# A change to a kernel

A Trainium2 kernel in raw Bass. Each change is traced through the code before it is run; then its result is given, and at the end why.

## The inputs

From the reference program:

~~~python
D_MODEL = 1024
BATCH = 1
SEQ = 512
DEPTH = 1
CHUNK = 64
N_FOX_HEADS = 8
N_SB_HEADS = 8
HEAD_DIM = D_MODEL // (N_FOX_HEADS + N_SB_HEADS)
FOX_WIDTH = N_FOX_HEADS * HEAD_DIM
SB_WIDTH = N_SB_HEADS * HEAD_DIM
MIX_WIDTH = FOX_WIDTH + SB_WIDTH
PROJ_DIM = 3 * FOX_WIDTH + N_FOX_HEADS + 3 * SB_WIDTH
Q_BLOCK = 128
N_EXPERTS = 32
TOP_K = 4
D_FF = D_MODEL
SWIGLU_LIMIT = 7.0
SWIGLU_ALPHA = 1.702
MOE_BLOCK = 128
RMS_EPS = 1e-5
kernel_name = "hymba_fox_stickbreaking_moe_block"
_drawn_inputs = setup_inputs
def setup_inputs(seed: int = 0) -> dict:
    key = jax.random.key(seed)
    ks = jax.random.split(key, 16)
    nrm = jax.random.normal
    L = DEPTH
    x = nrm(ks[0], (BATCH, SEQ, D_MODEL), jnp.float32)
    norm1_g = 1.0 + 0.02 * nrm(ks[1], (L, D_MODEL), jnp.float32)
    w_in = nrm(ks[2], (L, D_MODEL, PROJ_DIM), jnp.float32) * D_MODEL ** -0.5
    b_f = jnp.linspace(1.0, 5.0, N_FOX_HEADS, dtype=jnp.float32)[None, :] + 0.1 * nrm(ks[3], (L, N_FOX_HEADS), jnp.float32)
    g_fox = 1.0 + 0.02 * nrm(ks[4], (L, FOX_WIDTH), jnp.float32)
    g_sb = 1.0 + 0.02 * nrm(ks[5], (L, SB_WIDTH), jnp.float32)
    w_out = nrm(ks[6], (L, MIX_WIDTH, D_MODEL), jnp.float32) * MIX_WIDTH ** -0.5
    norm2_g = 1.0 + 0.02 * nrm(ks[7], (L, D_MODEL), jnp.float32)
    w_router = nrm(ks[8], (L, D_MODEL, N_EXPERTS), jnp.float32) * D_MODEL ** -0.5
    b_router = 0.01 * nrm(ks[9], (L, N_EXPERTS), jnp.float32)
    w1 = nrm(ks[10], (L, N_EXPERTS, D_MODEL, 2 * D_FF), jnp.float32) * D_MODEL ** -0.5
    b1 = 0.01 * nrm(ks[11], (L, N_EXPERTS, 2 * D_FF), jnp.float32)
    w2 = nrm(ks[12], (L, N_EXPERTS, D_FF, D_MODEL), jnp.float32) * D_FF ** -0.5
    b2 = 0.01 * nrm(ks[13], (L, N_EXPERTS, D_MODEL), jnp.float32)
    norm_f_g = 1.0 + 0.02 * nrm(ks[14], (D_MODEL,), jnp.float32)
    return {"x": x, "norm1_g": norm1_g, "w_in": w_in, "b_f": b_f, "g_fox": g_fox,
            "g_sb": g_sb, "w_out": w_out, "norm2_g": norm2_g, "w_router": w_router,
            "b_router": b_router, "w1": w1, "b1": b1, "w2": w2, "b2": b2,
            "norm_f_g": norm_f_g}
def setup_inputs(seed=0):
    import zlib
    import numpy as np
    out = dict(_drawn_inputs(seed))
    spreads = {}
    factors = {'b1': 8.0, 'b2': 8.0, 'norm_f_g': 2.876}
    for name, (base, spread) in spreads.items():
        noise = np.random.default_rng([zlib.crc32(name.encode()), seed]).standard_normal(out[name].shape)
        drawn = base * np.exp(spread * noise) if base else spread * noise
        out[name] = __import__('jax').numpy.asarray(drawn.astype(out[name].dtype))
    for name, factor in factors.items():
        out[name] = (out[name] * factor).astype(out[name].dtype)
    return out
~~~

## The kernel

This version passes the check below. Parts that the changes do not touch are left out, as marked.

~~~python
import concourse.bass as bass
from concourse import mybir
from contextlib import ExitStack
F32 = mybir.dt.float32
F32R = mybir.dt.float32r
BF16 = mybir.dt.bfloat16
I32 = mybir.dt.int32
U32 = mybir.dt.uint32
ACT = mybir.ActivationFunctionType
ALU = mybir.AluOpType
AX = mybir.AxisListType
P = 128
D = 1024
KT = D // P
S = 512
# ... lines 16 to 19 left out
E = 32
TOPK = 4
EPS = 1e-5
LIMIT = 7.0
ALPHA = 1.702
MASKED = -1e30
BANK = 512
# ... lines 27 to 29 left out
STAGES = 4
# ... lines 31 to 33 left out
OVER = S * TOPK // P - 1
ITEMS = E + OVER
TILES = 24
GROUPS = ((0, 1), (2,), (3,))
W_IN_LOADS, W_OUT_LOADS = 12, 4
W_IN_PIECES, W_OUT_PIECES = TILES, KT
MOE0 = W_IN_PIECES + W_OUT_PIECES
OPROJ_PIECES = W_OUT_PIECES
W1P, W2P = 2 * KT, KT
AWAY = float(S)
WIDE = OVER + 1
FIN = (0, 2, 6, 4)
# ... lines 46 to 77 left out
def build(nc, x, norm1_g, w_in, b_f, g_fox, g_sb, w_out, norm2_g, w_router, b_router, w1, b1, w2, b2,
# ... lines 79 to 83 left out
    with ExitStack() as ctx:
        def sb(name, shape, dt=F32):
            return ctx.enter_context(nc.sbuf_tensor(name, shape, dt))
        def sem(name):
            return ctx.enter_context(nc.semaphore(name))
# ... lines 89 to 96 left out
        act_at = nc.sbuf_base - 8 * KT * S
        qk = sb("qk", [P, 16, S])
# ... lines 99 to 108 left out
        before = sb("before", [P, P], BF16)
# ... lines 110 to 114 left out
        wtab = sb("wtab", [P, ITEMS])
# ... lines 116 to 122 left out
        def over(name, shape, dt, at):
            return nc.alloc_sbuf_tensor_at(name, shape, dt, offset=at)[:]
        def in_slot(name, shape, dt, z, first=0):
            return over(name, shape, dt, ring_at + 4 * (z * SLOT + first))
# ... lines 127 to 130 left out
        xT_hi = act_hi[:, 0:D].rearrange("p (k s) -> p k s", k=KT)
        xT_lo = act_lo[:, 0:D].rearrange("p (k s) -> p k s", k=KT)
# ... lines 133 to 139 left out
        sel_raw = in_slot("sel_raw", [P, NH, P], F32, 0)
        pt_hi = in_slot("pt_hi", [P, 2, 13, P], F32R, 0)
        pt_lo = in_slot("pt_lo", [P, 2, 13, P], F32R, 0, 26 * P)
        f_sum = in_slot("f_sum", [P, S], F32, 3, 1024)
        f_neg = in_slot("f_neg", [P, S], F32, 3, 1536)
        av_hi = in_slot("av_hi", [P, 2, 2, BANK], F32R, 4)
        av_lo = in_slot("av_lo", [P, 2, 2, BANK], F32R, 5)
        wf_hi = in_slot("wf_hi", [P, KT, P], F32R, 6)
        g1b = in_slot("g1b", [P, D], F32, 4, 1024)
        wf_lo = in_slot("wf_lo", [P, KT, P], F32R, 6, 1024)
        sqjunk = in_slot("sqjunk", [P, D], F32, 5, 1024)
        fox_hi = in_slot("fox_hi", [P, 4, S], F32R, 4)
        fox_lo = in_slot("fox_lo", [P, 4, S], F32R, 5)
        stick_hi = in_slot("stick_hi", [P, 4, S], F32R, 6)
        stick_lo = in_slot("stick_lo", [P, 4, S], F32R, 7)
        xs_all = in_slot("xs_all", [P, TT, D], F32, 6)
        xs = [xs_all[:, t, :] for t in range(TT)]
        q_hi = over("q_hi", [P, 2, S], F32R, qk_at)
        q_lo = over("q_lo", [P, 2, S], F32R, qk_at + 4096)
        k_hi = over("k_hi", [P, 2, S], F32R, qk_at + 8192)
        k_lo = over("k_lo", [P, 2, S], F32R, qk_at + 12288)
        v_hi = over("v_hi", [P, 2, TT, P], F32R, qk_at + 16384)
        v_lo = over("v_lo", [P, 2, TT, P], F32R, qk_at + 20480)
        vT = over("vT", [P, S], F32, qk_at + 24576)
        c_all = over("c_all", [P, S], F32R, qk_at + 26624)
        sel8 = over("sel8", [P, NH, P], F32R, qk_at + 28672)
        pbuf = over("pbuf", [P, 2, 2, BANK], F32, room_at)
        tri_raw = over("tri_raw", [P, P], F32, room_at)
        one_raw = over("one_raw", [P, P], F32, room_at + 512)
        f_max = over("f_max", [P, S], F32, room_at + 8192)
        bias1 = over("bias1", [P, D], F32R, room_at)
        wdT = over("wdT", [P, S], F32R, room_at + 4096)
        sel1 = over("sel1", [P, P], F32R, room_at + 6144)
        onehot = over("onehot", [P, S], F32R, room_at + 7168)
        sq_sum = [f_sum, f_neg]
        sq_new = f_max
        qk2 = qk[:].rearrange("p (a b) t -> p a (b t)", b=2)
        x2 = [ring[:, 10 * SLOT + t * D:10 * SLOT + (t + 1) * D] for t in range(TT)]
        tn = [qk2[:, i, :] for i in (0, 1, 4, 5)]
        tT = [slot(6 + h).rearrange("p (k t) -> p k t", k=4) for h in range(2)]
# ... lines 180 to 192 stand in the diff
        dense_all = over("dense_all", [P, D], F32, act_at + 4 * 3 * D)
        dense_k = dense_all[:, 0:512].rearrange("p (a e) -> p a e", e=E)
        dense = dense_all[:, 512:512 + 3 * TT * E].rearrange("p (t r e) -> p t r e", r=3, e=E)
        y_hi = act_hi[:, 2 * D:3 * D]
        y_lo = act_lo[:, 2 * D:3 * D]
        g2b = slot(8)[:, 0:D]
        small = slot(8)[:, D:2 * D]
# ... lines 200 to 205 left out
        rt = qk[:, 12:16, :].rearrange("p a t -> p (a t)")
# ... lines 207 to 209 left out
        oh = part(0, 512).rearrange("p (a e) -> p a e", e=E)
# ... lines 211 to 224 left out
        w_lo = part(916, 16)
        pick = part(952, 256).rearrange("p (a e) -> p a e", e=E)
        none = part(1976, 16)
        eidx = part(1992, OVER)
        zpair = [ctx.enter_context(nc.psum_tensor(f"zpair{i}", [P, 2, BANK], F32)) for i in range(2)]
        bank = [zpair[i // 2][:, i % 2, :] for i in range(4)]
        bank += [ctx.enter_context(nc.psum_tensor(f"bank{i}", [P, BANK], F32))[:] for i in range(4, 8)]
# ... lines 232 to 242 left out
        row1 = cols[:, 76:92]
# ... lines 244 to 271 left out
        r2_ready = sem("r2_ready")
        x2_out, tn_out = sem("x2_out"), sem("tn_out")
        x2_turned, tT_copied, logits_done, x2_gained = (sem(n) for n in ("x2_turned", "tT_copied", "logits_done", "x2_gained"))
# ... lines 275 to 280 stand in the diff
        b2_in, b2_hi, b2_lo = sem("b2_in"), sem("b2_hi"), sem("b2_lo")
        dense_r, dense_mm, wdT_hi, wdT_lo = sem("dense_ready"), sem("dense_mm"), sem("wdT_hi"), sem("wdT_lo")
        last_hi, last_col, last_lo_out, onehot_r = sem("last_hi"), sem("last_col"), sem("last_lo_out"), sem("onehot_ready")
        fin_mm, fin_added = sem("fin_mm"), sem("fin_added")
        gath_zero = sem("gath_zero")
        idx_copied, gathered, x_turned, xT_hi_r, xT_lo_r = (sem(n) for n in ("idx_copied", "gathered", "x_turned", "xT_hi_ready", "xT_lo_ready"))
# ... lines 287 to 297 left out
        def link(eng, name, ins):
            count[name] += 1
            ins.then_inc(steps[name], 1)
# ... lines 301 to 309 left out
        def piece_stage(stage, wo, g):
            if g < TILES:
                return stage[:, g % STAGES, :].rearrange("p (k n) -> p k n", k=KT)
            return stage[:, g % STAGES, :] if g < TILES + 4 else wo[:, g - TILES - 4, :]
# ... lines 314 to 317 left out
        class Run:
            def __init__(self, first, n, base):
                self.first, self.n, self.base = first, n, base
# ... lines 321 to 336 left out
        def _(sp):
# ... lines 338 to 366 left out
            for g in range(4):
                sp.dma_start(b1raw[32 * g:32 * g + 32, :], b1[0][:, g // 2 * D:(g // 2 + 1) * D]).then_inc(bias_in, 16)
# ... lines 369 to 398 left out
                load_w1(0, c, moe_slot(c))
            for c in range(SLOTS):
                if c == 0:
# ... lines 402 to 407 stand in the diff
                load_body(1, 0, c, None if c < 4 else MAIN.freed_first(c - 4))
            with sp.Fori(2, E) as t:
                for c in range(SLOTS):
# ... lines 411 to 419 left out
            n_over = sp.value_load(novi[0:1, 0:1], min_val=0, max_val=OVER)
            with sp.If(n_over > 0):
# ... lines 422 to 432 left out
                with sp.Fori(2, OVER) as t:
# ... lines 434 to 436 left out
                el = expert(OVER - 1)
                for c in range(KT, SLOTS):
                    z = moe_slot((24 * OVER - 8) // 2 + c - KT)
                    k = 2 * (c - KT)
                    sp.wait_ge(*REST.freed(OVER - 1, c - KT))
                    sp.dma_start(slot(z).rearrange("p (k n) -> p k n", k=2),
                                 w2_d[bass.ds(el, 1), k:k + 2].rearrange("e k p n -> p (e k) n")).then_inc(full[z], 16)
            sp.wait_ge(split_lo, MAIN.split(E - 1, W1P + W2P - 1))
# ... lines 445 to 453 left out
        def _(pool):
# ... lines 455 to 464 left out
            def constant(ins):
                made[0] += 1
                ins.then_inc(consts, 1)
# ... lines 468 to 490 left out
            constant(count_up(row1, [[P, TT], [0, TOPK]], -S, 1))
# ... lines 492 to 502 left out
            def gather(i):
                first = isinstance(i, int) and i == 0
                if first:
# ... lines 506 to 512 left out
                nc.gpsimd.indirect_dma_start(out=gath, out_offset=None, in_=tn_d[:, :],
                                             in_offset=bass.IndirectOffsetOnAxis(ap=gtab[:, 0:1] if first else gidx[:, 0:1], axis=0),
                                             bounds_check=bound, oob_is_err=False).then_inc(gathered, 16)
            def scatter(i):
# ... lines 517 to 521 left out
                nc.gpsimd.indirect_dma_start(out=x2_d[:, :], out_offset=bass.IndirectOffsetOnAxis(ap=sidx[:, 0:1], axis=0),
                                             in_=yout, in_offset=None, bounds_check=bound, oob_is_err=False,
                                             compute_op=ALU.add).then_inc(scattered, 16)
                pool.wait_ge(scattered, i * 16 + 16)
                pool.sem_inc(yout_free, 1)
# ... lines 527 to 555 stand in the diff
                link(pool, "pool", ins)
            def summed(x):
                for n in (16, 8, 4, 2, 1):
                    step(nc.gpsimd.tensor_tensor(x[:, :, 0:n], x[:, :, 0:n], x[:, :, n:2 * n], ALU.add))
            step(nc.gpsimd.tensor_tensor(over_oba, oh, oba.unsqueeze(1).to_broadcast([P, 16, E]), ALU.mult))
            summed(over_oba)
            step(nc.gpsimd.tensor_tensor(oba_k, over_oba[:, :, 0], jm, ALU.add))
            pool.sem_inc(over_item, 1)
            pool.wait_ge(over_cmp, 1)
            for c, values in enumerate((row1, w_hi.bitcast(F32), w_lo)):
                nc.gpsimd.tensor_tensor(over_pay[:, :, c, :], over_hit, values.unsqueeze(2).to_broadcast([P, 16, WIDE]), ALU.mult)
            summed(over_le)
            nc.gpsimd.tensor_copy(eidx, over_le[:, :, 0]).then_inc(over_made, 1)
            dk = dense_k.rearrange("p (t k) e -> p t k e", k=TOPK)
            step(nc.gpsimd.tensor_tensor(dense_k, oh, w4.unsqueeze(2).to_broadcast([P, 16, E]), ALU.mult))
            step(nc.gpsimd.tensor_tensor(dk[:, :, 0:2, :], dk[:, :, 0:2, :], dk[:, :, 2:4, :], ALU.add))
            for r in range(3):
                nc.gpsimd.tensor_tensor(dense[:, :, r, :], dk[:, :, 0, :], dk[:, :, 1, :], ALU.add).then_inc(dense_r, 1)
# ... lines 574 to 581 left out
            n_over = pool.value_load(novi[0:1, 0:1], min_val=0, max_val=OVER)
            def last_scatter():
# ... lines 584 to 587 left out
                for part, done, at in ((y_hi.bitcast(F32), scattered, 16 * E), (y_lo.bitcast(F32), last_lo_out, 16)):
                    nc.gpsimd.indirect_dma_start(out=x2_d[:, :], out_offset=bass.IndirectOffsetOnAxis(ap=sidx[:, 0:1], axis=0),
                                                 in_=part, in_offset=None, bounds_check=bound, oob_is_err=False,
                                                 compute_op=ALU.add).then_inc(done, 16)
# ... lines 592 to 604 left out
        def _(act):
            def hi(dst, src, wait_full, wait_used):
# ... lines 607 to 610 left out
                nc.scalar.copy(dst, src).then_inc(split_hi, 1)
# ... lines 612 to 617 left out
            def h_scale(t):
# ... lines 619 to 621 left out
                nc.scalar.activation(rs1[:, t:t + 1], ss1[:, t:t + 1], ACT.Ln, scale=1.0 / D, bias=epsc).then_inc(h_sq, 1)
# ... lines 623 to 640 left out
            def proj_evac(tile):
# ... lines 642 to 644 left out
                if r == 2:
                    if p:
                        act.wait_ge(v_turned, p)
                    nc.scalar.copy(vT[:], b).then_inc(vt_copied, 1)
# ... lines 649 to 653 left out
            def v_evac(p):
# ... lines 655 to 658 left out
                nc.scalar.copy(v_hi[:, p % 2], b.rearrange("p (t d) -> p t d", t=TT)).then_inc(proj_hi, 1)
# ... lines 660 to 680 left out
            def fox_exp(s):
# ... lines 682 to 688 left out
                for m in range(2):
                    ins = nc.scalar.activation(pbuf[:, b, m, 0:n], zpair[b][:, m, 0:n], ACT.Exp,
                                               bias=negmax[:, 2 * b + m:2 * b + m + 1],
                                               accum_out=rsum[:, 2 * b + m:2 * b + m + 1])
                ins.then_inc(p_ready, 1)
# ... lines 694 to 728 left out
            nc.scalar.copy(wf_hi[:].rearrange("p k (g c) -> p k g c", g=4)[:, :, :, 0:NH],
                           wfraw[:].unsqueeze(2).to_broadcast([P, KT, 4, NH])).then_inc(f_split, 1)
# ... lines 731 to 766 left out
            nc.scalar.copy(bias1[:], b1raw).then_inc(bias_hi, 1)
            def turned(j):
                act.wait_ge(x2_turned, j + 1)
                nc.scalar.copy(tT[j % 2][:, :, j // 2 * P:(j // 2 + 1) * P], fbank[j].rearrange("p (k t) -> p k t", k=4)).then_inc(tT_copied, 1)
# ... lines 771 to 773 left out
            def root(t):
                act.wait_ge(x2_sq, t + 1)
                nc.scalar.activation(rs2[:, t:t + 1], ss2[:, t:t + 1], ACT.Ln, scale=1.0 / D, bias=epsc).then_inc(x2_rs, 1)
# ... lines 777 to 782 left out
            def weights_exp(g):
                w = w4[:, TOPK * GROUPS[g][0]:TOPK * (GROUPS[g][-1] + 1)]
# ... lines 785 to 801 left out
            turned(7)
            root(3)
            normal(3)
# ... lines 805 to 812 stand in the diff
                   (full[z], turns) if h == 0 else None, used_at)
            def x_evac(t):
                act.wait_ge(x_turned, t + 1)
                nc.scalar.copy(xT_hi[:, 0:4, :], bank[6][:].rearrange("p (k t) -> p k t", k=4)).then_inc(xT_hi_r, 1)
                nc.scalar.copy(xT_hi[:, 4:8, :], bank[7][:].rearrange("p (k t) -> p k t", k=4)).then_inc(xT_hi_r, 1)
            def a_evac(t):
                act.wait_ge(a_turned, t + 1)
                for h in range(2):
                    nc.scalar.copy(aT_hi[:, 4 * h:4 * h + 4, :], bank[6 + h][:].rearrange("p (k t) -> p k t", k=4)).then_inc(aT_hi_r, 1)
            def gate(t):
                act.wait_ge(clipped, 2 * t + 1)
                wait(act, act_made, t)
                nc.scalar.activation(sig, glu, ACT.Gelu_apprx_sigmoid).then_inc(sig_done, 1)
            def y_evac(t, used_at):
# ... lines 827 to 829 left out
                for h in range(2):
                    ins = nc.scalar.activation(yout[:, h * BANK:(h + 1) * BANK], bank[4 + h][:], ACT.Copy,
                                               scale=wcol[:])
                ins.then_inc(y_ready, 1)
            def run_items(run):
                q0, n, b, T0 = run.first, run.n, run.base, run.turn0
                ub = b - OPROJ_PIECES
                def turns(z, k):
                    return 16 * (loads_before(z) + k)
# ... lines 839 to 854 stand in the diff
                        s = j // 2
# ... lines 856 to 861 stand in the diff
                            a_evac(t - 1)
                        if j == 14 and first and b == MOE0:
                            act.wait_ge(dense_mm, 1)
                            nc.scalar.copy(wdT[0:96, :], bank[4][0:96, :]).then_inc(wdT_hi, 1)
                        if j == 19:
                            gate(t)
                        if j == 21 and not last:
                            x_evac(t + 1)
                body(1, first=True)
# ... lines 871 to 873 left out
                y_evac(q0 + n - 2, ub + 24 * n - 8)
                a_evac(q0 + n - 1)
                for j in range(W2P):
                    c = (24 * n - 8) // 2 + j // 2
                    z = moe_slot(c)
                    hi_moe(j, z, turns(z, T0 + c // SLOTS + 1), ub + 24 * n - 8 + j - STAGES + 1)
                if b != MOE0:
                    y_evac(q0 + n - 1, ub + 24 * n)
# ... lines 882 to 889 left out
            nc.scalar.copy(b2r[0:96, :], b2raw[0:96, :]).then_inc(b2_hi, 1)
            last_high(MAIN.base - OPROJ_PIECES + 24 * E)
            act.wait_ge(over_ready, 1)
            n_over = act.value_load(novi[0:1, 0:1], min_val=0, max_val=OVER)
# ... lines 894 to 896 left out
            for t in range(TT):
# ... lines 898 to 900 left out
                nc.scalar.activation(rs3[:, t:t + 1], ss3[:, t:t + 1], ACT.Sqrt, scale=1.0 / D, bias=epsc).then_inc(fin_rs, 1)
        @block.vector
        def _(dve):
            def chained(ins):
                link(dve, "dve", ins)
            def loose(ins):
                count["dve"] += 1
                ins.then_inc(steps["dve"], 1)
# ... lines 909 to 914 left out
            def h_scaled(t):
                dve.wait_ge(h_rs, t + 1)
                nc.vector.scalar_tensor_tensor(out=xs[t], in0=xs[t], scalar=r1[:, t:t + 1], in1=g1b,
                                               op0=ALU.mult, op1=ALU.mult).then_inc(h_norm, 1)
# ... lines 919 to 935 left out
            def proj_lo_part(tile):
# ... lines 937 to 948 left out
                nc.vector.scalar_tensor_tensor(out=l[:, p % 2, :], in0=b, scalar=1.0 if r else HD ** -0.5,
                                               in1=h[:, p % 2, :].bitcast(F32), op0=ALU.mult, op1=ALU.subtract).then_inc(proj_lo, 1)
            def forget_gate(part):
                if part == 0:
                    dve.wait_ge(f_mm, 1)
                    nc.vector.tensor_scalar(f_sum[:], bank[5], bfc, None, ALU.add).then_inc(f_steps, 1)
                    dve.wait_ge(f_steps, 1)
                    nc.vector.scalar_tensor_tensor(out=f_neg[:], in0=f_sum[:], scalar=-1.0, in1=f_sum[:], op0=ALU.mult, op1=ALU.min).then_inc(f_steps, 1)
# ... lines 957 to 960 left out
                else:
                    nc.vector.tensor_copy(c_all[:], f_sum[:]).then_inc(c_split, 1)
                    dve.wait_ge(c_split, 1)
                    for g in (1, 3):
                        r = slice(32 * g, 32 * g + 32)
                        ins = nc.vector.tensor_tensor(c_all[r, :], f_sum[r, :], c_all[r, :].bitcast(F32), ALU.subtract)
                    ins.then_inc(c_split, 1)
            def sp_cols(i):
                return slice(P * i * (i + 1) // 2, P * (i + 1) * (i + 2) // 2)
            def softplus(s):
# ... lines 971 to 973 left out
                nc.vector.scalar_tensor_tensor(out=l[:, :, 0:n], in0=zpair[s % 2][:, :, 0:n], scalar=0.0,
                                               in1=l[:, :, 0:n], op0=ALU.max, op1=ALU.add).then_inc(sp_raw, 1)
# ... lines 976 to 990 left out
            def fox_max(s):
# ... lines 992 to 996 left out
                nc.vector.tensor_scalar(negmax[:, 2 * b:2 * b + 2], smax, -1.0, None, ALU.mult).then_inc(neg_ready, 1)
            def fox_scale(s):
# ... lines 999 to 1001 left out
                for m in range(2):
                    ins = nc.vector.tensor_scalar(pbuf[:, b, m, 0:n], pbuf[:, b, m, 0:n],
                                                  rinv[:, 2 * b + m:2 * b + m + 1], None, ALU.mult)
                ins.then_inc(ps_ready, 1)
# ... lines 1006 to 1011 left out
            def mix_lo_part(kind, c):
                hi_t, lo_t = (stick_hi, stick_lo) if kind else (fox_hi, fox_lo)
                done = 2 * (4 * (1 - kind) + c)
                for m in range(2):
                    half = slice(64 * m, 64 * m + 64)
                    dve.wait_ge(mix_sq, done + m + 1)
                    nc.vector.scalar_tensor_tensor(out=lo_t[half, c, :], in0=obank[m][half, :],
                                                   scalar=gmix[half, 4 * kind + c:4 * kind + c + 1],
                                                   in1=hi_t[half, c, :].bitcast(F32), op0=ALU.mult, op1=ALU.subtract).then_inc(mix_lo, 1)
                if c:
                    if c > 1:
                        dve.wait_ge(sq_added, 3 * (1 - kind) + c - 1)
                    ins = nc.vector.tensor_tensor(sq_sum[kind][:], sq_sum[kind][:], sq_new[:], ALU.add).then_inc(sq_added, 1)
# ... lines 1025 to 1027 left out
            def add_oproj(half, j, b):
# ... lines 1029 to 1034 left out
                nc.vector.scalar_tensor_tensor(out=dst, in0=b, scalar=rm[:, o + t:o + t + 1], in1=dst,
                                               op0=ALU.mult, op1=ALU.add).then_inc(x2_add, 1)
# ... lines 1037 to 1095 left out
            nc.vector.tensor_tensor(wrg, wrt, g2col.unsqueeze(2).to_broadcast([P, KT, E]), ALU.mult).then_inc(wrg_ready, 1)
# ... lines 1097 to 1099 left out
            def lists(g):
# ... lines 1101 to 1116 left out
                nc.vector.tensor_tensor(w4[:, a].rearrange("p (t k) -> p t k", k=TOPK), v84[:, :, 0:TOPK],
                                        v84[:, :, 0:1].to_broadcast([P, n, TOPK]), ALU.subtract).then_inc(exp_in, 1)
                dve.wait_ge(steps["dve"], count["dve"])
                chained(nc.vector.tensor_copy(kf[:, a].rearrange("p (t k) -> p t k", k=TOPK), i84))
                chained(nc.vector.tensor_tensor(oh[:, a], iota_e.unsqueeze(1).to_broadcast([P, TOPK * n, E]),
                                                kf[:, a].unsqueeze(2).to_broadcast([P, TOPK * n, E]), ALU.is_equal))
                with nc.allow_low_precision(reason="the sum of at most one 1 and zeros is exact"):
                    nc.vector.tensor_reduce(chosen[:, ts[0] * E:(ts[0] + n) * E].rearrange("p (t e) -> p t e", e=E),
                                            oh[:, a].rearrange("p (t k) e -> p t e k", k=TOPK), AX.X, ALU.add).then_inc(onehots, 1)
            def softmax(g):
                ts = GROUPS[g]
                n = len(ts)
                a = slice(TOPK * ts[0], TOPK * (ts[0] + n))
                w, s = w4[:, a].rearrange("p (t k) -> p t k", k=TOPK), sumw[:, ts[0]:ts[0] + n]
                dve.wait_ge(exp_out, g + 1)
                chained(nc.vector.tensor_reduce(s, w, AX.X, ALU.add))
                chained(nc.vector.reciprocal(s, s))
                chained(nc.vector.tensor_tensor(w, w, s.unsqueeze(2).to_broadcast([P, n, TOPK]), ALU.mult))
                chained(nc.vector.tensor_copy(w_hi[:, a], w4[:, a]))
                nc.vector.tensor_tensor(w_lo[:, a], w4[:, a], w_hi[:, a].bitcast(F32), ALU.subtract).then_inc(w_ready, 1)
            def slots(g):
                ts = GROUPS[g]
                n = len(ts)
                a = slice(TOPK * ts[0], TOPK * (ts[0] + n))
                pos = pos_bank[g][:, 0:n * E].rearrange("p (t e) -> p t e", e=E)
                dve.wait_ge(pos_mm, g + 1)
                chained(nc.vector.tensor_tensor(pick[:, 0:TOPK * n].rearrange("p (t k) e -> p t k e", k=TOPK),
                                                oh[:, a].rearrange("p (t k) e -> p t k e", k=TOPK),
                                                pos.unsqueeze(2).to_broadcast([P, n, TOPK, E]), ALU.mult))
                chained(nc.vector.tensor_reduce(pos_k[:, a], pick[:, 0:TOPK * n], AX.X, ALU.add))
                nc.vector.tensor_tensor(ohslot[:, a], iotas[:].unsqueeze(1).to_broadcast([P, TOPK * n, P]),
                                        pos_k[:, a].unsqueeze(2).to_broadcast([P, TOPK * n, P]), ALU.is_equal).then_inc(slots_ready, 1)
# ... lines 1149 to 1152 left out
                nc.vector.tensor_tensor(bias1[r, :], b1raw[r, :], bias1[r, :].bitcast(F32), ALU.subtract).then_inc(bias_lo, 1)
            add_oproj(1, 6, fbank[6])
            lists(0)
            add_oproj(1, 7, fbank[7])
# ... lines 1157 to 1169 stand in the diff
                chained(nc.vector.tensor_scalar(nov, cnt, float(P), None, ALU.is_gt))
                for j in (2, 3):
                    chained(nc.vector.scalar_tensor_tensor(out=nov, in0=cnt, scalar=float(j * P), in1=nov, op0=ALU.is_gt, op1=ALU.add))
                chained(nc.vector.tensor_tensor_scan(incl, nov, ones[:, 0:E], 0.0, ALU.add, ALU.mult))
                chained(nc.vector.tensor_tensor(oba, incl, nov, ALU.subtract))
                chained(nc.vector.tensor_scalar(jk, pos_k, float(P), None, ALU.is_ge))
                for j in (2, 3):
                    chained(nc.vector.scalar_tensor_tensor(out=jk, in0=pos_k, scalar=float(j * P), in1=jk, op0=ALU.is_ge, op1=ALU.add))
# ... lines 1178 to 1185 stand in the diff
                                        slot_k.unsqueeze(2).to_broadcast([P, 16, P]), ALU.is_equal)
                nc.vector.tensor_tensor(over_le, incl.unsqueeze(1).to_broadcast([P, OVER, E]),
                                        iotas[:, 0:OVER].unsqueeze(2).to_broadcast([P, OVER, E]), ALU.is_le)
# ... lines 1189 to 1199 stand in the diff
            def lo_moe(j, z, at):
                h = j % 2
                lo(stage_lo[:, j % STAGES, :], slot(z)[:, h * PIECE:(h + 1) * PIECE], stage_hi[:, j % STAGES, :], at)
            def turned_lo(dst_lo, dst_hi, ready, done, t):
                for h in range(2):
                    n = 4
                    dve.wait_ge(ready, t * 2 + (h + 1))
                    nc.vector.tensor_tensor(dst_lo[:, 4 * h:4 * h + n, :], bank[6 + h][:, 0:n * P].rearrange("p (k t) -> p k t", k=n),
                                            dst_hi[:, 4 * h:4 * h + n, :].bitcast(F32), ALU.subtract).then_inc(done, 1)
            def at_col(tab, i, rows=P):
                return tab[0:rows, i:i + 1] if isinstance(i, int) else tab[0:rows, bass.ds(i, 1)]
            def select1(i):
                wait(dve, sel1_used, i)
                nc.vector.tensor_copy(sel1[:], at_col(seltab, i).to_broadcast([P, P])).then_inc(sel1_r, 1)
            def weights(i):
                wait(dve, y_ready, i)
                nc.vector.tensor_copy(wcol[:], at_col(wtab, i)).then_inc(weight_ready, 1)
            def clip(t, part_, used_at):
                if part_ == 0:
                    dve.wait_ge(used, used_at)
                    wait(dve, sig_done, t)
                    for h in range(2):
                        ins = nc.vector.tensor_scalar(glu[:, h * BANK:(h + 1) * BANK], bank[h][:], LIMIT, None, ALU.min)
                else:
                    wait(dve, a_turned, t)
                    for h in range(2):
                        ins = nc.vector.tensor_scalar(lin[:, h * BANK:(h + 1) * BANK], bank[2 + h][:], LIMIT, -LIMIT,
                                                      ALU.min, ALU.max)
                ins.then_inc(clipped, 1)
            def gated(t):
                dve.wait_ge(sig_done, t + 1)
                dve.wait_ge(clipped, t * 2 + 2)
                nc.vector.scalar_tensor_tensor(out=lin, in0=lin, scalar=1.0, in1=sig, op0=ALU.add, op1=ALU.mult).then_inc(act_made, 1)
            def run_items(run):
                q0, n, b = run.first, run.n, run.base
# ... lines 1235 to 1261 stand in the diff
                        if j == 7 and not last:
                            select1(t + 1)
                        if j == 12:
                            turned_lo(aT_lo, aT_hi, aT_hi_r, aT_lo_r, t - 1)
                        if j == 14 and first and b == MOE0:
                            dve.wait_ge(wdT_hi, 1)
                            nc.vector.tensor_tensor(wdT[32:64, :], bank[4][32:64, :], wdT[32:64, :].bitcast(F32), ALU.subtract).then_inc(wdT_lo, 1)
                        if j == 18:
                            clip(t, 0, r * 24 + (ub - 8 + W1P))
                            clip(t, 1, None)
                        if j == 21 and not last:
                            turned_lo(xT_lo, xT_hi, xT_hi_r, xT_lo_r, t + 1)
                body(1, first=True)
# ... lines 1275 to 1277 left out
                gated(q0 + n - 1)
                turned_lo(aT_lo, aT_hi, aT_hi_r, aT_lo_r, q0 + n - 1)
                for j in range(W2P):
                    c = (24 * n - 8) // 2 + j // 2
                    lo_moe(j, moe_slot(c), run.split(n, j))
                    if j == 0:
                        weights(q0 + n - 1)
            def last_low():
                for h in range(2):
                    half = slice(h * BANK, (h + 1) * BANK)
                    dve.wait_ge(last_hi, h + 1)
                    ins = nc.vector.scalar_tensor_tensor(out=y_lo[:, half], in0=bank[4 + h][:], scalar=wcol[:],
                                                         in1=y_hi[:, half].bitcast(F32), op0=ALU.mult, op1=ALU.subtract)
                ins.then_inc(y_ready, 1)
# ... lines 1292 to 1296 left out
            n_over = dve.value_load(novi[0:1, 0:1], min_val=0, max_val=OVER)
            with dve.If(n_over > 0):
                dve.wait_ge(last_col, 1)
                nc.vector.tensor_scalar(last_rows[:], last_rows[:], 2.0 * S, None, ALU.add).then_inc(last_col, 1)
# ... lines 1301 to 1303 left out
            for t in range(TT):
                nc.vector.tensor_scalar(onehot[:, t * P:(t + 1) * P], iotas[:], float(t * P), last_rows[:], ALU.add, ALU.is_equal).then_inc(onehot_r, 1)
            dve.wait_ge(gf_in, 16)
            def added(t):
                dve.wait_ge(fin_in[t], 16)
                dve.wait_ge(fin_mm, t + 1)
                for h in range(2):
                    half = total(t)[:, h * BANK:(h + 1) * BANK]
                    ins = nc.vector.tensor_tensor(half, bank[FIN[t] + h], half, ALU.add)
                ins.then_inc(fin_added, 1)
            def final(t):
# ... lines 1315 to 1317 left out
                nc.vector.scalar_tensor_tensor(out=acc, in0=acc, scalar=r3[:, t:t + 1], in1=gfb, op0=ALU.mult,
                                               op1=ALU.mult).then_inc(fin_ready, 1)
# ... lines 1320 to 1326 left out
        def _(pe):
# ... lines 1328 to 1509 left out
            pe.wait_ge(split_lo, MOE0 - 1)
# ... lines 1511 to 1519 left out
            pe.wait_ge(split_lo, MOE0)
# ... lines 1521 to 1541 left out
            def positions(g):
                pe.wait_ge(onehots, g + 1)
                ts = GROUPS[g]
                for t in ts:
                    for v in range(t + 1):
# ... lines 1547 to 1560 stand in the diff
            fox_block(5)
            turn_x2(2)
            turn_x2(3)
# ... lines 1564 to 1568 left out
            turn_x2(5)
            fox_block(7)
            positions(0)
            logits(2)
# ... lines 1573 to 1589 stand in the diff
                mm.then_inc(over_mm, 1)
            def turn_x(t):
                pe.wait_ge(gathered, t * 16 + 16)
                for k in range(KT):
# ... lines 1594 to 1606 left out
                mm.then_inc(sel1_used, 1)
            def second_free(t):
                wait(pe, y_ready, t)
                pe.wait_ge(wdT_lo, 1)
# ... lines 1611 to 1616 stand in the diff
            def multiply(j, at, T_hi, T_lo, k, b0, stop, start=False):
                pe.wait_ge(split_lo, at)
                for (w, m) in ((T_hi, stage_hi), (T_hi, stage_lo), (T_lo, stage_hi)):
                    for h in range(2):
                        mm = pe.matmul(bank[b0 + h][:], w[:, k, :], m[:, j % STAGES, h * BANK:(h + 1) * BANK],
                                       start=start and w is T_hi and m is stage_hi, stop=stop and w is T_lo)
                mm.then_inc(used, 1)
            def run_items(run):
# ... lines 1625 to 1632 stand in the diff
                    over_table()
# ... lines 1634 to 1641 stand in the diff
                        if j == 10 and first and b == MOE0:
                            dense_turn()
                    pe.wait_ge(aT_lo_r, t * 2)
                    if not last:
                        turn_x(t + 1)
                    second_free(t - 1)
                    for j in range(W2P):
                        multiply(j, run.split(r, W1P + j), aT_hi, aT_lo, j, 4, j == KT - 1, j == 0)
                body(1, first=True)
# ... lines 1651 to 1653 left out
                turn_a(q0 + n - 1)
                pe.wait_ge(aT_lo_r, 2 * (q0 + n))
                second_free(q0 + n - 1)
                for j in range(W2P):
# ... lines 1658 to 1661 left out
            n_over = pe.value_load(novi[0:1, 0:1], min_val=0, max_val=OVER)
            with pe.If(n_over > 0):
                run_items(REST)
                pe.wait_ge(y_ready, ITEMS)
# ... lines 1666 to 1699 left out
~~~

## The check

Each version is built for the chip and then run in the instruction-level simulator with its race detector on. The run must end, and the outputs must be finite and agree with the reference within bounds. A version can fail by a data race, a semaphore race, a deadlock, NaN or inf, wrong values, a read of memory that it has not written, or a refusal by the build. The simulator fills memory that was never written with NaN and refuses most reads of bytes that still belong to an earlier tile.

## Change 1, to the kernel above

~~~diff
--- before.py
+++ after.py
@@ -180,13 +180,14 @@
         ohslot = over("ohslot", [P, 16, P], F32R, qk_at + 16 * S)
         over_slot = over("over_slot", [P, 16, P], F32R, qk_at + 32 * S)
         pay_at = qk_at + 48 * S + 4 * 1208
-        pays = [over("pay01", [P, 8, 3, E], F32R, pay_at), in_slot("pay2", [P, 4, 3, E], F32R, 8, 1632),
-                over("pay3", [P, 4, 3, E], F32R, pay_at)]
+        pays = [over("pay01", [P, 8, 3, E], F32R, pay_at), in_slot("pay2", [P, 4, 3, E], F32R, 9, D),
+                in_slot("pay3", [P, 4, 3, E], F32R, 9, D + 12 * E)]
         over_pay = over("over_pay", [P, 16, 3, WIDE], F32R, pay_at)
         w_hi = over("w_hi", [P, 16], F32R, qk_at + 48 * S + 4 * 936)
-        over_oba = qk[:, 4, :].rearrange("p (a e) -> p a e", e=E)
-        over_le = qk[:, 5, 0:OVER * E].rearrange("p (i e) -> p i e", e=E)
-        over_hit = qk[:, 7, 0:16 * WIDE].rearrange("p (a n) -> p a n", n=WIDE)
+        over_work = over("over_work", [P, D], F32, act_at + 4 * 2 * D)
+        over_oba = over_work[:, 0:512].rearrange("p (a e) -> p a e", e=E)
+        over_le = over_work[:, 512:512 + OVER * E].rearrange("p (i e) -> p i e", e=E)
+        over_hit = over("over_hit", [P, 16, WIDE], F32, act_at + 4 * (KT * S + 2 * D))
         b1raw = slot(9)[:, 0:D]
         b2raw = over("b2raw", [P, D], F32, act_at + 4 * (KT * S + 3 * D))
         b2r = act_hi[:, 3 * D:4 * D]
@@ -275,6 +276,7 @@
         wrg_ready, lg_mm = sem("wrg_ready"), sem("lg_mm")
         exp_in, exp_out, onehots, pos_mm, counted = (sem(n) for n in ("exp_in", "exp_out", "onehots", "pos_mm", "counted"))
         w_ready, pay_ready, slots_ready, tab_mm, tables, wt_copied = (sem(n) for n in ("w_ready", "pay_ready", "slots_ready", "tab_mm", "tables", "wt_copied"))
+        rows_ready, wt_mm, wt_added = sem("rows_ready"), sem("wt_mm"), sem("wt_added")
         over_in, over_item, over_cmp, over_made, over_mm, over_copied, over_ready = (
             sem(n) for n in ("over_in", "over_item", "over_cmp", "over_made", "over_mm", "over_copied", "over_ready"))
         bias_hi, bias_lo = sem("bias_hi"), sem("bias_lo")
@@ -402,6 +404,7 @@
                     sp.wait_ge(tables, 1)
                 if c == 1:
                     sp.wait_ge(bias_lo, 2)
+                    sp.wait_ge(wt_mm, 1)
                 if c == 2:
                     sp.wait_ge(x2_out, 16 * TT)
                     sp.wait_ge(x2_turned, 2 * TT)
@@ -527,29 +530,32 @@
             def gained(t):
                 pool.wait_ge(x2_add, 2 * TT + 2 * t + 2)
                 nc.gpsimd.tensor_tensor(tn[t], x2[t], g2b, ALU.mult).then_inc(x2_gained, 1)
-            def payload(g):
+            def paid(g, c, values):
                 a, n = TOPK * GROUPS[g][0], TOPK * len(GROUPS[g])
+                return nc.gpsimd.tensor_tensor(pays[g][:, :, c, :], oh[:, a:a + n], values[:, a:a + n].unsqueeze(2).to_broadcast([P, n, E]), ALU.mult)
+            def pay_rows(g):
                 pool.wait_ge(onehots, g + 1)
+                paid(g, 0, row1).then_inc(rows_ready, 1)
+            def pay_weights(g):
                 pool.wait_ge(w_ready, g + 1)
-                if g == 2:
-                    pool.wait_ge(tab_mm, 1)
-                for c, values in enumerate((row1, w_hi.bitcast(F32), w_lo)):
-                    ins = nc.gpsimd.tensor_tensor(pays[g][:, :, c, :], oh[:, a:a + n], values[:, a:a + n].unsqueeze(2).to_broadcast([P, n, E]), ALU.mult)
-                ins.then_inc(pay_ready, 1)
+                paid(g, 1, w_hi.bitcast(F32))
+                paid(g, 2, w_lo).then_inc(pay_ready, 1)
             pool.wait_ge(g2_in, 16)
             gained(0)
             gained(1)
             gained(2)
-            payload(0)
+            pay_rows(0)
             gained(3)
-            payload(1)
-            payload(2)
+            pay_rows(1)
+            pay_rows(2)
             pool.wait_ge(tn_out, 16 * TT)
             nc.gpsimd.memset(gath, 0.0).then_inc(gath_zero, 1)
             pool.sem_inc(yout_free, 1)
             pool.wait_ge(gath_zero, 1)
             pool.wait_ge(tables, 1)
             gather(0)
+            for g in range(len(GROUPS)):
+                pay_weights(g)
             gather(1)
             pool.wait_ge(over_in, 1)
             def step(ins):
@@ -805,8 +811,6 @@
             weights_exp(1)
             weights_exp(2)
             nc.scalar.preload_act_table_set("gelu_apprx_sigmoid_and_others")
-            act.wait_ge(tables, 1)
-            nc.scalar.copy(wtab[:, 0:E], bank[5][:, E:2 * E]).then_inc(wt_copied, 1)
             def hi_moe(j, z, turns, used_at):
                 h = j % 2
                 hi(stage_hi[:, j % STAGES, :], slot(z)[:, h * PIECE:(h + 1) * PIECE],
@@ -839,16 +843,14 @@
                 for j in range(W1P):
                     if j == STAGES:
                         x_evac(q0)
+                        if b == MOE0:
+                            act.wait_ge(wt_mm, 1)
+                            nc.scalar.copy(wtab[:, 0:E], bank[4][:, 0:E]).then_inc(wt_copied, 1)
                     z = moe_slot(j // 2)
                     if b == MOE0 and j < STAGES:
                         hi_moe(j, z, turns(z, T0 + 1), None)
                     else:
                         hi_moe(j, z, turns(z, T0 + 1), ub + j - STAGES + 1)
-                gate(q0)
-                x_evac(q0 + 1)
-                if b == MOE0:
-                    act.wait_ge(over_copied, 1)
-                    nc.scalar.copy(wtab[:, E:ITEMS], bank[5][:, P + WIDE:P + WIDE + OVER]).then_inc(over_copied, 1)
                 def body(r, first=False, last=False):
                     t = r + q0
                     for j in range(W1P + W2P):
@@ -856,6 +858,12 @@
                         z = (s + 8) % SLOTS
                         k = T0 if s < 4 else T0 + 1
                         hi_moe(j, z, r * 16 + turns(z, k), r * 24 + (ub - 8 + j - STAGES + 1))
+                        if j == 2 and first:
+                            x_evac(q0 + 1)
+                            gate(q0)
+                        if j == 5 and first and b == MOE0:
+                            act.wait_ge(over_copied, 1)
+                            nc.scalar.copy(wtab[:, E:ITEMS], bank[5][:, P + WIDE:P + WIDE + OVER]).then_inc(over_copied, 1)
                         if j == 3 and not first:
                             y_evac(t - 2, r * 24 + (ub - 8))
                         if j == 12:
@@ -1157,13 +1165,13 @@
             softmax(0)
             lists(1)
             slots(0)
-            softmax(1)
             lists(2)
             slots(1)
-            softmax(2)
             slots(2)
+            softmax(1)
             dve.wait_ge(tab_mm, 3)
             nc.vector.tensor_scalar(gtab[:, 0:E], bank[5][:, 0:E], AWAY, None, ALU.add).then_inc(tables, 1)
+            softmax(2)
             def overflow():
                 cnt = bank[1][:, 2 * E:3 * E]
                 dve.wait_ge(counted, 1)
@@ -1178,8 +1186,9 @@
                 chained(nc.vector.scalar_tensor_tensor(out=slot_k, in0=jk, scalar=-float(P), in1=pos_k, op0=ALU.mult, op1=ALU.add))
                 chained(nc.vector.tensor_scalar(none, jk, 0.0, -float(S), ALU.is_equal, ALU.mult))
                 nc.vector.scalar_tensor_tensor(out=jm, in0=jk, scalar=-1.0, in1=none, op0=ALU.add, op1=ALU.add).then_inc(over_in, 1)
+            def weight_table():
                 dve.wait_ge(wt_copied, 1)
-                chained(nc.vector.tensor_tensor(wtab[:, 0:E], wtab[:, 0:E], bank[5][:, 2 * E:3 * E], ALU.add))
+                nc.vector.tensor_tensor(wtab[:, 0:E], wtab[:, 0:E], bank[4][:, E:2 * E], ALU.add).then_inc(wt_added, 1)
             def over_lists():
                 dve.wait_ge(over_item, 1)
                 nc.vector.tensor_tensor(over_slot, iotas[:].unsqueeze(1).to_broadcast([P, 16, P]),
@@ -1189,11 +1198,13 @@
                 nc.vector.tensor_tensor(over_hit, iotas[:, 0:WIDE].unsqueeze(1).to_broadcast([P, 16, WIDE]),
                                         oba_k.unsqueeze(2).to_broadcast([P, 16, WIDE]), ALU.is_equal).then_inc(over_cmp, 1)
             def over_tables():
+                dve.wait_ge(over_made, 1)
                 chained(nc.vector.tensor_scalar(seltab[:, E:ITEMS], eidx, pmod, None, ALU.is_equal))
                 chained(nc.vector.tensor_scalar(eidtab[0:1, 0:OVER], eidx[0:1, :], E - 1.0, None, ALU.min))
                 chained(nc.vector.tensor_copy(novi[:], incl[0:1, E - 1:E]))
                 dve.wait_ge(over_mm, 1)
                 nc.vector.tensor_scalar(gtab[:, E:ITEMS], bank[5][:, P:P + OVER], AWAY, None, ALU.add).then_inc(over_copied, 1)
+            def over_weights():
                 dve.wait_ge(over_copied, 2)
                 nc.vector.tensor_tensor(wtab[:, E:ITEMS], wtab[:, E:ITEMS], bank[5][:, P + 2 * WIDE:P + 2 * WIDE + OVER], ALU.add).then_inc(over_ready, 1)
             overflow()
@@ -1235,27 +1246,33 @@
                 ub = b - OPROJ_PIECES
                 select1(q0)
                 for j in range(W1P):
-                    if j == STAGES:
+                    if j == STAGES - 1:
                         turned_lo(xT_lo, xT_hi, xT_hi_r, xT_lo_r, q0)
                     lo_moe(j, moe_slot(j // 2), run.split0 + j + 1)
-                    if j == 2:
+                    if j == 6:
+                        if b == MOE0:
+                            weight_table()
+                            dve.wait_ge(wt_added, 1)
                         weights(q0)
                     if j == 4:
                         select1(q0 + 1)
                     if j == 8 and b == MOE0:
                         over_lists()
-                if b == MOE0:
-                    dve.wait_ge(over_made, 1)
-                clip(q0, 0, ub + W1P)
-                clip(q0, 1, ub + W1P)
-                turned_lo(xT_lo, xT_hi, xT_hi_r, xT_lo_r, q0 + 1)
-                if b == MOE0:
-                    over_tables()
                 def body(r, first=False, last=False):
                     t = r + q0
                     for j in range(W1P + W2P):
                         lo_moe(j, (j // 2 + 8) % SLOTS, run.split(r, j))
-                        if j == 1:
+                        if j == 2 and first:
+                            clip(q0, 0, ub + W1P)
+                            clip(q0, 1, ub + W1P)
+                            turned_lo(xT_lo, xT_hi, xT_hi_r, xT_lo_r, q0 + 1)
+                        if j == 3 and first:
+                            if b == MOE0:
+                                over_tables()
+                            gated(q0)
+                        if j == 6 and first and b == MOE0:
+                            over_weights()
+                        if j == 1 and not first:
                             gated(t - 1)
                         if j == 5 and not first:
                             weights(t - 1)
@@ -1547,14 +1564,22 @@
                         mm = pe.matmul(pos_bank[g][:, (t - ts[0]) * E:(t - ts[0] + 1) * E], (before if v == t else onesB)[:],
                                        chosen[:, v * E:(v + 1) * E], start=v == 0, stop=v == t)
                 mm.then_inc(pos_mm, 1)
-            def table(g):
+            def row_table(g):
                 pe.wait_ge(slots_ready, g + 1)
-                pe.wait_ge(pay_ready, g + 1)
+                pe.wait_ge(rows_ready, g + 1)
                 a0 = TOPK * GROUPS[g][0]
                 for a in range(a0, TOPK * (GROUPS[g][-1] + 1)):
-                    mm = pe.matmul(bank[5][:, 0:3 * E], ohslot[:, a, :], pays[g][:, a - a0].rearrange("p c e -> p (c e)"),
+                    mm = pe.matmul(bank[5][:, 0:E], ohslot[:, a, :], pays[g][:, a - a0, 0, :],
                                    start=a == 0, stop=a == 4 * TOPK - 1)
                 mm.then_inc(tab_mm, 1)
+            def weight_table():
+                for g, tiles in enumerate(GROUPS):
+                    pe.wait_ge(pay_ready, g + 1)
+                    a0 = TOPK * tiles[0]
+                    for a in range(a0, TOPK * (tiles[-1] + 1)):
+                        mm = pe.matmul(bank[4][:, 0:2 * E], ohslot[:, a, :], pays[g][:, a - a0, 1:3, :].rearrange("p c e -> p (c e)"),
+                                       start=a == 0, stop=a == 4 * TOPK - 1)
+                mm.then_inc(wt_mm, 1)
             fox_block(4)
             turn_x2(0)
             turn_x2(1)
@@ -1573,17 +1598,17 @@
             turn_x2(6)
             turn_x2(7)
             logits(3)
-            table(0)
             positions(1)
-            table(1)
+            row_table(0)
             positions(2)
+            row_table(1)
             for v in range(TT):
                 mm = pe.matmul(bank[1][:, 2 * E:3 * E], onesB[:], chosen[:, v * E:(v + 1) * E], start=v == 0, stop=v == TT - 1)
             mm.then_inc(counted, 1)
-            table(2)
+            row_table(2)
             def over_table():
                 pe.wait_ge(over_made, 1)
-                pe.wait_ge(wt_copied, 1)
+                pe.wait_ge(tables, 1)
                 for a in range(4 * TOPK):
                     mm = pe.matmul(bank[5][:, P:P + 3 * WIDE], over_slot[:, a, :], over_pay[:, a].rearrange("p c n -> p (c n)"),
                                    start=a == 0, stop=a == 4 * TOPK - 1)
@@ -1611,6 +1636,7 @@
                 pe.wait_ge(over_ready, 1)
             def dense_turn():
                 pe.wait_ge(dense_r, 3)
+                pe.wait_ge(wt_added, 1)
                 for t in range(TT):
                     mm = pe.transpose(bank[4][0:96, t * P:(t + 1) * P], dense[:, t].rearrange("p r e -> p (r e)"), identF[:])
                 mm.then_inc(dense_mm, 1)
@@ -1625,8 +1651,12 @@
                 q0, n, b, T0 = run.first, run.n, run.base, run.turn0
                 bias_1(q0)
                 turn_x(q0)
-                pe.wait_ge(xT_lo_r, 2 * q0 + 2)
+                if b == MOE0:
+                    weight_table()
+                pe.wait_ge(xT_lo_r, 2 * q0 + 1)
                 for j in range(W1P):
+                    if j == W2P:
+                        pe.wait_ge(xT_lo_r, 2 * q0 + 2)
                     multiply(j, run.split0 + j + 1, xT_hi, xT_lo, j // 2, 2 * (j % 2), j >= W1P - 2)
                 turn_x(q0 + 1)
                 if b == MOE0:
@@ -1634,8 +1664,10 @@
                 def body(r, first=False, last=False):
                     t = r + q0
                     bias_1(t)
-                    pe.wait_ge(xT_lo_r, t * 2 + 2)
+                    pe.wait_ge(xT_lo_r, t * 2 + (1 if first else 2))
                     for j in range(W1P):
+                        if j == W2P and first:
+                            pe.wait_ge(xT_lo_r, t * 2 + 2)
                         multiply(j, run.split(r, j), xT_hi, xT_lo, j // 2, 2 * (j % 2), j >= W1P - 2)
                         if j == 8:
                             turn_a(t - 1)
~~~

### Trace

1. Hunks, in order.
- Overlays: `pays[1]` and `pays[2]` go to slot 9, words D.. and D+384... `over_oba`/`over_le` move from qk rows 4 and 5 into `over_work` (act_hi words 2D:3D), and `over_hit` from qk row 7 to act_lo 2D...
- Three semaphores: `rows_ready`, `wt_mm`, `wt_added`.
- SP: load c==1 also waits `wt_mm`.
- Pool: payload split into rows (c=0) and weights (c=1,2); weights come after `gather(0)`.
- ACT: weight copy leaves the pre-MoE code and reads bank 4 at prologue j==STAGES; `x_evac(q0+1)`, `gate(q0)` and the overflow copy enter the first body.
- DVE: softmax order changed, `weight_table`, `over_weights`, and clips inside the first body.
- PE: `row_table` in bank 5[0:E], `weight_table` in bank 4[0:2E], positions reordered, half-tile waits on `xT_lo_r`.

2. Shapes. `pays[1]` is 4·3·32 = 384 words, 1024..1408; `pays[2]` is 1408..1792. A slot is viewed with k=2 rows of a piece of 2·BANK = 1024 words, so 2048 words. `b1raw` holds 0..1024. No overlap. GROUPS lengths 2,1,1 give 8,4,4 picks, which match. `over_le` needs 15·32 = 480 of 512 words; `over_hit` needs 256.

3. Can slot 9 be reloaded too soon? Body piece pair c uses slot (c+8)%SLOTS, so c==1 is slot 9, and it now has `sp.wait_ge(wt_mm, 1)`. PE increments that on the last weight-table matmul, after all row tables on the same queue; matmuls complete in order per the Trainium skill's TensorE page. Closed. The wait cannot deadlock: the prologue uses slots 0..7 and `weight_table` precedes any use of c==1.

4. Is slot 8 released too early, since `tables` now fires before `softmax(2)`? SP loads c==0 after `tables`. The old `pays[1]` left slot 8. `chosen` is last read by the `counted` matmuls, before `row_table(2)`. softmax(2) touches `w4`, `sumw`, `w_hi`, `w_lo`. `w_hi` is at rt word 936, `w_lo` at 916..932, and `w4` is read by Pool much later for `dense_k`. The placement of `sumw` is left out; the four-word gap 932..936 fits its one word per tile, but that is no proof. No printed fault.

5. Does `ohslot` survive until `weight_table`? It covers 8192 bytes from qk_at+16·S, which is qk rows 4..7. The old `over_oba`, `over_le`, `over_hit` lay there and have all left. `over_slot` is rows 8..11. If the clip outputs lie in rows 4..7, DVE reaches them only after its `wt_copied` wait, which ACT raises after `wt_mm`. The old `over_made` wait before the clips protected Pool buffers in rows 4, 5, 7, and these are gone. Closed.

6. `over_pay` overlays `pays[0]`. Pool writes it after `over_cmp`; DVE raises that in `over_lists` at j==8, after its j==6 `weight_table`, thus after `wt_mm`. Closed.

7. New home in act 2D:3D. xT takes 0:D, dense 3D:4D, y_hi/y_lo use 2D:3D only for the last expert. Pool writes there after `over_in`, which follows `tables` and every projection. The b2/dense area is disjoint. No collision among printed lines.

8. Bank 4. PE's `weight_table` waits `pay_ready` 3, which follows `w_ready` 3 and therefore all earlier DVE reads. ACT reads columns 0:E after `wt_mm`; DVE reads E:2E after `wt_copied`, so the two never meet. The next PE writer in that bank is `dense_turn` with `pe.wait_ge(wt_added, 1)`; expert outputs come later. Its first matmul has start=True, and no other group is open there. Closed.

9. Bank 5. `over_table` now waits `tables`, after DVE's only read of 0:E. The accumulation still interleaves with positions, in another order. DVE reads `bank[5][:, P:P + OVER]` after `over_mm`, ACT after `over_copied` 1, DVE again after 2, and `second_free` waits `over_ready`. Ordered.

10. Position banks. `positions(1)` formerly followed `table(0)`, hence slots(0). Now it may overlap slots(0)'s read, and `positions(2)` may overlap slots(1). Would they share a bank? `pos_bank` is left out. `positions(2)` still follows `row_table(0)` and so slots(0), which suits an alternating or distinct assignment. `counted` in bank 1 follows `row_table(1)`, slots(1) done, as before. Only adjacent groups sharing a bank would fail; not shown.

11. ACT lost `wait_ge(tables, 1)` before reusing `stage_hi` with no `used` wait. ACT still passes `weights_exp(2)`, which depends on lists(2), `logits(3)` and thus on PE having finished `fox_block(7)` in order. `turned(7)` also precedes. The stage reads by the output projection are complete.

12. Pool payloads. `pay_rows(g)` needs only `onehots` g+1, with `oh` written ahead of it. `pay_weights` waits `w_ready` 1, 2, 3; softmax runs 0, 1, 2 in order. c=1 and c=2 are written by one engine and increment on the last, each core keeping its own partitions. PE reads disjoint c=0 meanwhile.

13. Half waits. Piece j uses k=j//2, so j=0..7 use k=0..3, filled by `turned_lo` h=0 at count 2t+1. At j==8 both prologue and first body wait 2t+2. `turn_a` at j==8 rewrites banks 6 and 7 after that wait. Later bodies keep 2t+2. For q0=0 the values are 1 and 2, then 3 and 4; for REST with q0=32 they are 65, 66. Closed.

14. Deadlock in the prologue. ACT splits 0..3, then `x_evac(0)`, then `wt_mm`. PE gets there through `gathered` and `pay_ready`, with no need of ACT's prologue steps. DVE at j==3 waits `xT_hi_r`, already on its way. At j==6 DVE waits `wt_copied`; then `over_lists` needs `over_item`, reached after `gather(1)`, whose predecessor tile PE already turned. No cycle.

15. Deadlock in the first body. ACT pieces 0..3 need `used` up to ub+16, the whole prologue, which needs no body step. At j==2 DVE clips, and ACT evacuates tile 1 then gates on `clipped` 1. DVE's `turned_lo` waits that evacuation. PE's piece 0 then runs, giving ub+17 for ACT j==4. DVE j==3 waits `over_made`, `over_mm` (PE's table precedes body pieces) and `sig_done`. ACT j==5 waits `over_copied` 1 from DVE j==3; DVE j==6 waits 2. All forward. `turn_a(0)` at j==8 has gated(0) behind it. In REST the same order holds without tables.

16. `weights(q0)` now sits at j==6, after `wt_added`; `wcol` is first used at r=2, j==3. `weight_ready` totals are unchanged. cnt in bank 1 is read by `overflow` before `select1(q0)`, on which the bias matmul depends through sel1.

17. Weighing. No printed fault found. The riskiest new accesses are the late `ohslot` and `pays` reads in PE's `weight_table`, closed by `sp.wait_ge(wt_mm, 1)` and the `wt_copied` chain. Residual doubt lies in unseen `pos_bank` (a bank race) and `sumw`. The forecast is a pass.

Verdict before the run: it passes the check (chance of passing: 77 in 100).

### Result

The version passed the check. It also gave the right result on a Trainium2 chip.

## Why change 1 passed

A near version failed with a data race:

~~~text
RaceCondition: Single-core race (core 0)
WRITE(qk) without proper synchronization with prior op READ(ohslot_85) which is PE instruction #1691, but this WRITE is only synchronized with PE instructions through #1690.
Prior Instruction I-5839 :  PE Matmult wait:S[pay_ready]>=1 out=[dt.float32@bank4_set:[[512, 128], [1, 64]]] in=[dt.float32r@pay01_87_set+32:[[768, 128], [1, 64]], dt.float32r@ohslot_85_set:[[2048, 128], [1, 128]]] start_tensor_calc=True stop_tensor_calc=False tile_size=(128, 128) tile_position=(0, 0) 
[cut]
~~~

From that version to this one:

~~~diff
--- before.py
+++ after.py
@@ -185,7 +185,8 @@
         over_pay = over("over_pay", [P, 16, 3, WIDE], F32R, pay_at)
         w_hi = over("w_hi", [P, 16], F32R, qk_at + 48 * S + 4 * 936)
-        over_oba = qk[:, 4, :].rearrange("p (a e) -> p a e", e=E)
-        over_le = qk[:, 5, 0:OVER * E].rearrange("p (i e) -> p i e", e=E)
-        over_hit = qk[:, 7, 0:16 * WIDE].rearrange("p (a n) -> p a n", n=WIDE)
+        over_work = over("over_work", [P, D], F32, act_at + 4 * 2 * D)
+        over_oba = over_work[:, 0:512].rearrange("p (a e) -> p a e", e=E)
+        over_le = over_work[:, 512:512 + OVER * E].rearrange("p (i e) -> p i e", e=E)
+        over_hit = over("over_hit", [P, 16, WIDE], F32, act_at + 4 * (KT * S + 2 * D))
         b1raw = slot(9)[:, 0:D]
         b2raw = over("b2raw", [P, D], F32, act_at + 4 * (KT * S + 3 * D))
~~~

The easiest place to break was `ohslot`. It lies at `qk_at + 16 * S`, which is qk rows 4 to 7, and the change keeps it live longer. In the earlier kernel all table matmuls preceded `tables`, which Pool awaits before `gather(0)`, so a later Pool write to qk row 4 was safe. Now `tables` follows only `row_table`; PE's `weight_table` reads `ohslot` after `turn_x(q0)`, and Pool waits for none of those reads before its first overflow write into `over_oba`.

The line that keeps this right is `over_work = over("over_work", [P, D], F32, act_at + 4 * 2 * D)`, from which `over_oba` and `over_le` are cut, with `over_hit` moved likewise.

The near version kept `over_oba = qk[:, 4, :]`. Its message names a WRITE(qk) unsynchronized with PE instruction #1691, a matmul into bank 4 with `wait:S[pay_ready]>=1` that reads `ohslot` at its start. That is the first weight-table matmul, and its 128 words are the start of row 4. The writer is not named, but the repair moves only `over_oba`, `over_le` and `over_hit`. DVE makes the first writes to the last two in `over_lists`, which it reaches after `wt_copied`. That leaves Pool's writes into `over_oba`, of which the multiply is the first. The rule comes from the code and the message: a write over an overlay needs an ordering after its last reader.

The trace in hindsight. The forecast was right. Step 5 decided it: it puts `ohslot` on rows 4 to 7 and finds that the overflow buffers "have all left", which is the difference from the near version. Step 17 is incomplete: it says the late `ohslot` reads are "closed by `sp.wait_ge(wt_mm, 1)` and the `wt_copied` chain", and leaves out the relocation. The first guards the slot 9 reload and the second orders DVE; neither stops Pool's first `over_oba` write, and the relocation does. Step 8 is false in part: the first write into bank 4 waits only for `pay_ready` 1, as the near version's message shows; it is still after DVE's earlier reads, because Pool waits for `tables` before `pay_weights(0)`. Step 12's last sentence is false but harmless: `pay_weights` runs after `tables`, so after every `row_table` matmul, and PE no longer reads c=0 then. The other recounted numbers hold: 1024..1408 and 1408..1792, `used` at ub+16 and ub+17, `xT_lo_r` at 65 and 66. Steps 4 and 10 rested on left-out `sumw` and `pos_bank`; the pass settles both for the simulator, and the right chip result agrees without proving order there.

To carry over. When a change moves matmuls behind a semaphore that used to cover them, list every overlay of their operands and check that each other engine's first write there is still ordered after the last read, or lies elsewhere.
